# A change to a kernel

A Trainium2 kernel in raw Bass. Each change is traced through the code before it is run; then its result is given, and at the end why.

## The inputs

From the reference program:

~~~python
D_MODEL = 1024
BATCH = 1
SEQ = 1024
DEPTH = 1
DEC_BATCH = 8
DEC_SEQ = 1
PAST_LEN = 4096
PAGE_SIZE = 128
MLA_HEADS = 8
Q_LORA = 384
KV_LORA = 256
QK_NOPE = 64
QK_ROPE = 32
V_HEAD = 64
Q_BLOCK = 128
RET_HEADS = 4
RET_DK = 128
RET_DV = 256
RET_CHUNK = 128
PEER_HEADS = 8
N_KEYS = 128
N_EXPERTS = N_KEYS * N_KEYS
PEER_DQ = 256
PEER_TOPK = 16
PEER_BLOCK = 128
ROPE_BASE = 10000.0
EPS = 1e-6
IN_WIDTH = Q_LORA + KV_LORA + QK_ROPE + 2 * RET_HEADS * RET_DK + 2 * RET_HEADS * RET_DV + 2 * D_MODEL
kernel_name = 'hybrid_mla_retention_peer_step'
_drawn_inputs = setup_inputs
def setup_inputs(seed: int = 0) -> dict:
    key = jax.random.key(seed)
    ks = jax.random.split(key, 24)
    f32 = jnp.float32
    n_pages = PAST_LEN // PAGE_SIZE
    n_phys = (DEC_BATCH * n_pages * 5) // 4
    def nrm(k, shape, scale):
        return jax.random.normal(k, shape, f32) * scale
    def gain(k, shape):
        return 1.0 + 0.02 * jax.random.normal(k, shape, f32)
    page_table = jax.random.permutation(ks[5], n_phys)[: DEC_BATCH * n_pages].reshape(DEC_BATCH, n_pages).astype(jnp.int32)
    return {
        'x_prompt': nrm(ks[0], (BATCH, SEQ, D_MODEL), 1.0),
        'x_sample': nrm(ks[1], (DEC_BATCH, DEC_SEQ, D_MODEL), 1.0),
        'cache_ckv': nrm(ks[2], (DEPTH, n_phys, PAGE_SIZE, KV_LORA), 1.0),
        'cache_krope': nrm(ks[3], (DEPTH, n_phys, PAGE_SIZE, QK_ROPE), 1.0),
        'state_ret': nrm(ks[4], (DEPTH, DEC_BATCH, RET_HEADS, RET_DK, RET_DV), RET_DK ** -0.5),
        'page_table': page_table,
        'attn_norm_g': gain(ks[6], (DEPTH, D_MODEL)),
        'w_in': nrm(ks[7], (DEPTH, D_MODEL, IN_WIDTH), D_MODEL ** -0.5),
        'q_norm_g': gain(ks[8], (DEPTH, Q_LORA)),
        'w_uq': nrm(ks[9], (DEPTH, Q_LORA, MLA_HEADS * (QK_NOPE + QK_ROPE)), Q_LORA ** -0.5),
        'kv_norm_g': gain(ks[10], (DEPTH, KV_LORA)),
        'w_uk': nrm(ks[11], (DEPTH, KV_LORA, MLA_HEADS, QK_NOPE), KV_LORA ** -0.5),
        'w_uv': nrm(ks[12], (DEPTH, KV_LORA, MLA_HEADS, V_HEAD), KV_LORA ** -0.5),
        'ret_norm_g': gain(ks[13], (DEPTH, RET_HEADS * RET_DV)),
        'w_oa': nrm(ks[14], (DEPTH, MLA_HEADS * V_HEAD, D_MODEL), (MLA_HEADS * V_HEAD) ** -0.5),
        'w_ob': nrm(ks[15], (DEPTH, RET_HEADS * RET_DV, D_MODEL), (RET_HEADS * RET_DV) ** -0.5),
        'w_out': nrm(ks[16], (DEPTH, D_MODEL, D_MODEL), D_MODEL ** -0.5),
        'ffn_norm_g': gain(ks[17], (DEPTH, D_MODEL)),
        'peer_w_q': nrm(ks[18], (DEPTH, D_MODEL, PEER_HEADS * PEER_DQ), D_MODEL ** -0.5),
        'peer_sub_keys': nrm(ks[19], (DEPTH, 2, PEER_HEADS, N_KEYS, PEER_DQ // 2), (PEER_DQ // 2) ** -0.5),
        'peer_u': nrm(ks[20], (DEPTH, N_EXPERTS, D_MODEL), D_MODEL ** -0.5),
        'peer_v': nrm(ks[21], (DEPTH, N_EXPERTS, D_MODEL), PEER_HEADS ** -0.5),
        'final_norm_g': gain(ks[22], (D_MODEL,)),
    }
def setup_inputs(seed=0):
    import zlib
    import numpy as np
    out = dict(_drawn_inputs(seed))
    spreads = {}
    factors = {'cache_krope': 2.79,
     'q_norm_g': 8.0,
     'kv_norm_g': 2.738,
     'ret_norm_g': 10.425,
     'final_norm_g': 7.679,
     'ffn_norm_g': 4.343}
    for name, (base, spread) in spreads.items():
        noise = np.random.default_rng([zlib.crc32(name.encode()), seed]).standard_normal(out[name].shape)
        drawn = base * np.exp(spread * noise) if base else spread * noise
        out[name] = __import__('jax').numpy.asarray(drawn.astype(out[name].dtype))
    for name, factor in factors.items():
        out[name] = (out[name] * factor).astype(out[name].dtype)
    return out
~~~

## The kernel

This version passes the check below. Parts that the changes do not touch are left out, as marked.

~~~python
from contextlib import ExitStack
import numpy as np
import concourse.bass as bass
from concourse import mybir
ALU = mybir.AluOpType
ACT = mybir.ActivationFunctionType
F32 = mybir.dt.float32
I32 = mybir.dt.int32
U32 = mybir.dt.uint32
AX = mybir.AxisListType.X
ds = bass.ds
P = 128
EPS = 1e-6
ROPE_BASE = 10000.0
TOPK = 16
NEG = -1e30
# ... lines 17 to 21 left out
        self.sem, self.per = sem, per
    def wait(self, eng, t, k=None):
        value = t * self.per + (self.per if k is None else k)
        if isinstance(value, int) and value <= 0:
            return
        eng.wait_ge(self.sem, value)
class Link:
    def __init__(self, sem):
        self.sem, self.k = sem, 0
# ... lines 31 to 34 left out
    def mark(self, ins):
        ins.then_inc(self.sem, 1)
        self.k += 1
# ... lines 38 to 40 left out
    def __init__(self, filled, drained, order, banks, blocks, before=None):
        self.filled, self.drained, self.banks, self.before, self.blocks = filled, drained, banks, before, blocks
        self.at, self.fills, self.total, fills = {}, {}, 0, 0
# ... lines 44 to 49 left out
    def bank(self, t, name, i=0):
        return self.banks[self.at[t, name][i] % len(self.banks)]
# ... lines 52 to 60 left out
    def wait_drained(self, eng, t, name, i=0):
        if t >= 0:
            eng.wait_ge(self.drained, self.at[t, name][i] + 1)
def program(nc, a, out, const):
    _, SEQ, D = a["x_prompt"].shape
    NB = a["x_sample"].shape[0]
    _, NPHYS, PAGE, KVL = a["cache_ckv"].shape
    ROPE = a["cache_krope"].shape[3]
    _, _, RH, RDK, RDV = a["state_ret"].shape
    NPAGES = a["page_table"].shape[1]
# ... lines 71 to 74 left out
    _, _, PH, NK, PD = a["peer_sub_keys"].shape
    assert PAGE == P and NK == P and PD == P and RDK == P and D == 1024 and NB == 8
    HD = NOPE + ROPE
    T = SEQ // P
    KC = D // P
    QC = QL // P
    SCALE = float(HD) ** -0.5
# ... lines 82 to 88 left out
    BW = 512
# ... lines 90 to 93 left out
    for name, w, at, width in (("rg", w_in, O_RG, D), ("ob", w_ob, 0, D), ("oa", w_oa, 0, D), ("gate", w_in, O_GA, 2 * D),
                               ("out", w_out, 0, D), ("wq", w_q, 0, 2 * PH * PD)):
        stream += [(name, w, at + c, BW) for c in range(0, width, BW)]
    count = {}
    for name, _, _, _ in stream:
        count[name] = count.get(name, 0) + 1
    WSLOTS = 4
    KPS = 2
# ... lines 102 to 107 left out
        for i, (name, w, c, wd) in enumerate(b for b in stream if b[0] == part):
# ... lines 109 to 111 left out
    def used_through(t, name, i):
        return sum(load_at[t, name, i])
    with ExitStack() as ctx:
        def sb(name, words, dt=F32):
            return ctx.enter_context(nc.sbuf_tensor(name, [P, words], dt))
        def sem(name):
            return ctx.enter_context(nc.semaphore(name))
        def signal(name, per=1):
            return Signal(sem(name), per)
        def grid(ap, n):
            return ap.rearrange("p (a b) -> p a b", a=n)
        ident = sb("ident", P)
# ... lines 124 to 140 left out
        KV = sb("KV", max(NH * SEQ, NPAGES * KVL) + max(T * NH * VH, NPAGES * ROPE + 3072))
        VAT = max(NH * SEQ, NPAGES * KVL)
# ... lines 143 to 146 left out
        wbuf = sb("wbuf", WSLOTS * KPS * BW)
        px = sb("px", D)
# ... lines 149 to 151 left out
        pg = [sb(f"pg{i}", P) for i in range(2)]
# ... lines 153 to 157 left out
        WK = sb("WK", max(4 * D, NPAGES * P) + 8)
# ... lines 159 to 163 left out
        oa = WK[:, 3 * D:4 * D]
        rqk = WK[:, 3 * D:4 * D]
        rqt, rqd, rkt, kd = (WK[:, i * 512:(i + 1) * 512] for i in range(4))
        at = WK[:, 3 * D:3 * D + 512]
        wide = sb("wide", 2 * D)
        t2, oret = wide[:, 0:D], wide[:, D:2 * D]
        qb = sb("qb", NH * HD)
# ... lines 171 to 178 left out
        ssq = sb("ssq", 2 * PH)
# ... lines 180 to 187 left out
        i0, i1 = sb("i0", P), sb("i1", P)
        gs = sb("gs", 2 * PH)
# ... lines 190 to 207 left out
        p_owner = decay_t[0:NB, 0:P]
        p_rank = decay_t[0:TOPK, P:2 * P]
        p_sel = decay_t[:, 2 * P:2 * P + NB + TOPK]
        p_tmp = decay_t[:, 3 * P:4 * P]
        p_idf, p_wt, p_dots, p_ga, p_gb, p_coef = (q_decay[:, i * PH:(i + 1) * PH] for i in range(6))
        p_selc = q_decay[:, P:P + PH * NB]
        p_id = pe_id[T % 2][:, 0:PH]
        p_x = t2
        p_u = [rows[:, i * D:(i + 1) * D] for i in range(4)] + [WK[:, i * D:(i + 1) * D] for i in range(4)]
        p_v = [KV[:, i * D:(i + 1) * D] for i in range(7)] + [xt[:, :]]
        PS = ctx.enter_context(nc.psum_tensor("PS", [P, 8 * 512], F32))
        bank = [PS[:, i * 512:(i + 1) * 512] for i in range(8)]
# ... lines 220 to 227 left out
        w_used = sem("w_used")
# ... lines 229 to 245 left out
        A = Jobs(sem("act_filled"), sem("act_drained"), a_order, bank[0:3], blocks)
        DJ = Jobs(sem("dve_filled"), sem("dve_drained"),
# ... lines 248 to 253 left out
        AS = Jobs(sem("s_act_filled"), sem("s_act_drained"), [(0, n, c) for n, c in s_names], bank[0:2], blocks, A)
        DS = Jobs(sem("s_dve_filled"), sem("s_dve_drained"), [(0, "out", 2), (0, "pscore", 4)], [PS[:, 4 * 512:6 * 512]],
# ... lines 256 to 275 left out
        q_rstd_in = signal("q_rstd_in")
# ... lines 277 to 282 stand in the diff
        pdl = Link(sem("expert_steps"))
# ... lines 284 to 286 left out
        v_pe_used = signal("v_pe_used")
        v_dve_used = signal("v_dve_used")
        NPAIR = PH * TOPK
# ... lines 290 to 298 left out
        pe_before = [sum(on_pe[:n]) for n in range(T * NPAIR + 1)]
        dve_before = [n - pe_before[n] for n in range(T * NPAIR + 1)]
# ... lines 301 to 337 left out
        s_zero = sem("s_zero")
# ... lines 339 to 348 stand in the diff
        s_max = signal("s_max")
# ... lines 350 to 364 left out
        p_built = sem("p_built")
        p_spread = sem("p_spread")
# ... lines 367 to 373 stand in the diff
        p_summed = sem("p_summed")
        block = ctx.enter_context(nc.Block())
        def sp_blocks(sp, t, name):
            for i in range(count[name]):
                n0, k = load_at[t, name, i]
                for n in range(n0, n0 + k):
                    _, _, w, k0, kn, c, wd = loads[n]
                    if n >= WSLOTS:
                        sp.wait_ge(w_used, n + 1 - WSLOTS)
                    at = (n % WSLOTS) * KPS * BW
# ... lines 384 to 395 left out
        def sp_front(sp, t, sample=False):
# ... lines 397 to 420 left out
        def sp_store_y(sp, t, n=P):
            y_ready.wait(sp, t)
            dst = (out["y_p"][0][ds(t * P, P), :] if n == P else out["y_s"].rearrange("b s d -> (b s) d"))
# ... lines 424 to 434 left out
        def s_state_buf(b):
            at_ = VAT + NPAGES * ROPE + b % 3 * RH * RDV
            return KV[:, at_:at_ + RH * RDV]
        def sp_sample(sp):
            pv_done.wait(sp, T - 1)
            def load_state(b):
                sp.dma_start(s_state_buf(b).rearrange("p (h e) -> p h e", h=RH),
                             a["state_ret"][0][ds(b, 1)].rearrange("o h d e -> d (o h) e")).then_inc(s_state_in[b % 3], 16)
            def load_pages(g):
                _, numbers = nc.values_load_multi_w_load_instructions(
                    pages_reg[0:1, 4 * g:4 * g + 4], engines=[mybir.EngineType.SP], min_val=0, max_val=NPHYS - 1)
                if g >= PAGE_SLOTS:
                    sp.wait_ge(s_pv.sem, g - PAGE_SLOTS + 1)
                for k, page in enumerate(numbers):
                    sp.dma_start(page_at(g)[:, k * KVL:(k + 1) * KVL],
                                 a["cache_ckv"][0][ds(page, 1)].rearrange("o p c -> (o p) c")).then_inc(s_pages[g % PAGE_SLOTS], 16)
# ... lines 451 to 457 stand in the diff
                if b + 2 < NB:
# ... lines 459 to 479 left out
        def _(sp):
# ... lines 481 to 517 left out
        def pool_gathers(pool):
            for i, (kind, n) in enumerate(turns):
                t, m = divmod(n, NPAIR)
                if kind == "u" and m == 0:
                    chosen.wait(pool, t)
# ... lines 523 to 527 left out
        def _(pool):
            nc.gpsimd.memset(state[:, :], 0.0).then_inc(zeroed, 1)
# ... lines 530 to 539 stand in the diff
                return min(pairs, (i + 1) * pairs // FRONT_YIELDS)
            done = 0
# ... lines 542 to 562 left out
        def transposes(J, t, pe, name, i, chunks, n=P, m=P):
# ... lines 564 to 568 left out
        def pe_block(pe, J, t, name, i, lhs, bnk=None):
            n0, slots = load_at[t, name, i]
            tj = 0 if t == T else t
            if bnk is None:
                J.may_fill(pe, tj, name, i)
                bnk = J.bank(tj, name, i)[:, 0:loads[n0][6]]
            for n in range(n0, n0 + slots):
# ... lines 576 to 582 stand in the diff
                if slots == 4 and n == n0 + 1:
                    yield name
            yield name
        def pe_linA(pe, t):
            J, tj = (AS, 0) if t == T else (A, t)
# ... lines 588 to 603 left out
        def pe_front(pe, t, sample=False):
            J, DD = (AS, DS) if sample else (A, DJ)
# ... lines 606 to 730 left out
                        last = nc.tensor.matmul(DD.bank(tj, "pscore", i)[:, (2 * c + k) * P:(2 * c + k + 1) * P],
                                                WK[:, q * P:(q + 1) * P], keys_t[:, g * P:(g + 1) * P], start=True, stop=True)
# ... lines 733 to 872 left out
        def pe_experts(pe):
            for step in range(STEPS):
                n = step - LAG
                if n >= 0 and on_pe[n]:
# ... lines 877 to 885 left out
                    last.then_inc(v_pe_used.sem, 1)
# ... lines 887 to 889 left out
        def _(pe):
# ... lines 891 to 894 left out
            pe.wait_ge(KJ.drained, 4)
            pe.sem_inc(keys_read, 1)
            for _ in pe_linA(pe, 0):
                pass
            experts = pe_experts(pe)
            beside(pe_front(pe, 0), experts, 0)
# ... lines 901 to 921 stand in the diff
            if load_at[t, name, i][1] == 4:
                yield name
            act.wait_ge(w_used, used_through(t, name, i))
            emit(J.bank(tj, name, i)).then_inc(J.drained, 1)
            yield name
# ... lines 927 to 935 stand in the diff
            for k in range(count):
                g = count * i + k
                last = nc.scalar.activation(dst[:, g * P:(g + 1) * P], b[:, k * P:(k + 1) * P], ACT.Copy,
                                            scale=gain[:, g:g + 1])
            last.then_inc(J.drained, 1)
        def act_x_load(act, t):
            A.wait_drained(act, t - 1, "wq", 3)
# ... lines 943 to 945 left out
            else:
                act.dma_start(xload, a["x_prompt"][0][ds(t * P, P), :]).then_inc(x_in.sem, 16)
        def act_linA(act, t):
            J, tj = (AS, 0) if t == T else (A, t)
            for i in range(2):
                act_gained(act, J, tj, "xT", i, xt, attn_gain_t)
            yield "xT"
# ... lines 953 to 972 stand in the diff
            def gained(name, i, dst, gain, count=4):
                act_gained(act, J, tj, name, i, dst, gain, count)
            gained("qlT", 0, t2, q_gain_t, QC)
            act_drain(act, J, tj, "ckT", 0, lambda b: nc.scalar.activation(t2[:, 3 * P:5 * P], b[:, 0:2 * P], ACT.Copy))
            yield "lat"
            if not sample:
                act_drain(act, J, tj, "knat", 0, lambda b: nc.scalar.activation(
                    knat[:, :].rearrange("p (h d) -> p h d", h=NH)[:, :, 0:NOPE], b.rearrange("p (h d) -> p h d", h=NH), ACT.Copy))
                act_drain(act, J, tj, "value", 0, lambda b: nc.scalar.activation(
                    KV[:, ds(t * (NH * VH) + VAT, NH * VH)], b, ACT.Copy))
            for i in range(NU):
                if i == 1:
                    act_drain(act, J, tj, "rqT", 0, lambda b: nc.scalar.activation(rqt, b, ACT.Copy))
                    if not sample:
# ... lines 987 to 993 stand in the diff
                    last = nc.scalar.activation(junk[:, h * RDV:(h + 1) * RDV],
                                                oret[:, h * RDV:(h + 1) * RDV], ACT.Square,
                                                bias=rstat[:, RH + h:RH + h + 1], accum_out=rstat[:, 2 * RH + h:2 * RH + h + 1])
                last.then_inc(ret_squares.sem, 1)
            def normed():
                ret_rstd.wait(act, t)
                for h in range(RH):
                    nc.scalar.activation(oret[:, h * RDV:(h + 1) * RDV], oret[:, h * RDV:(h + 1) * RDV], ACT.Identity,
                                         bias=rstat[:, RH + h:RH + h + 1],
                                         scale=rstat[:, 3 * RH + h:3 * RH + h + 1]).then_inc(ret_normed.sem, 1)
# ... lines 1004 to 1012 left out
            else:
                yield "reto"
                for i in range(2):
                    J.wait_filled(act, tj, "reto", i)
                    for h in (2 * i, 2 * i + 1):
                        last = nc.scalar.activation(oret[:, h * RDV:(h + 1) * RDV],
                                                    J.bank(tj, "reto", i)[:, (h % 2) * RDV:(h % 2 + 1) * RDV], ACT.Copy,
                                                    accum_out=rstat[:, h:h + 1])
# ... lines 1021 to 1035 left out
                for h in range(NH):
                    max_ready.wait(act, t, h + 1)
                    w = (t + 1) * P
                    nc.scalar.activation(sc[h % 2][:, 0:w], sc[h % 2][:, 0:w], ACT.Exp, bias=nmx[:, h:h + 1], scale=SCALE,
                                         accum_out=sums[:, h:h + 1]).then_inc(probs_ready.sem, 1)
                    for i in range(groups):
                        w = min(512, (t + 1) * P - i * 512)
                        act_drain(act, J, tj, "probT", groups * h + i,
                                  lambda b: nc.scalar.activation(pt[:, i * 512:i * 512 + w], b[:, 0:w], ACT.Copy))
                    yield "head"
                    yield next(branch)
            if sample:
                yield from act_branch(act, J, t, tj)
# ... lines 1049 to 1062 stand in the diff
            yield "x2"
            DD = DS if sample else DJ
            def turned(i):
                act_drain(act, J, tj, "pqT", i, lambda b: nc.scalar.activation(WK[:, 4 * i * P:4 * (i + 1) * P], b, ACT.Copy))
            def scored(i):
                act_drain(act, DD, tj, "pscore", i, lambda b: nc.scalar.activation(
                    wide.rearrange("p (c g k) -> p c g k", c=2, g=PH)[:, :, 2 * i:2 * i + 2],
                    b[:, 0:4 * P].rearrange("p (c g k) -> p c g k", c=2, g=2), ACT.Copy))
            for i in range(4):
                if i > 0:
                    turned(i - 1)
                yield "wq"
                act.wait_ge(w_used, used_through(t, "wq", i))
# ... lines 1076 to 1085 stand in the diff
            if not sample:
                act_x_load(act, t + 1)
            turned(3)
            yield "pqT"
            scored(3)
            yield "top"
# ... lines 1092 to 1098 stand in the diff
            yield "end"
        junk = WK[:, 3 * D:4 * D]
        def act_sample(act):
            act_drain(act, AS, 0, "qnT", 0, lambda b: nc.scalar.activation(psq[0:NOPE, 0:NH * NB], b[0:NOPE, 0:NH * NB], ACT.Copy))
            AS.wait_filled(act, 0, "qrT")
# ... lines 1104 to 1106 left out
            last.then_inc(AS.drained, 1)
# ... lines 1108 to 1111 left out
            for i in range(4):
                act_drain(act, AS, 0, "ukT", i, lambda b: nc.scalar.activation(ukt[0:NOPE, 4 * i * P:4 * (i + 1) * P], b[0:NOPE, :], ACT.Copy))
# ... lines 1114 to 1123 left out
            for h in range(RH):
                last = nc.scalar.activation(oret[0:NB, h * RDV:(h + 1) * RDV],
                                            bank[6 if h < 2 else 2][0:NB, (h % 2) * RDV:(h % 2 + 1) * RDV], ACT.Copy,
                                            accum_out=rstat[0:NB, h:h + 1])
            last.then_inc(s_ret_sum, 1)
        def act_sample_attention(act):
# ... lines 1130 to 1135 left out
            def exponents(b):
                s_nm.wait(act, b)
                s_pt.wait(act, b - 1)
                nc.scalar.activation(WK[:, 0:D], PS[:, scores_at(b):scores_at(b) + 2 * 512], ACT.Exp, bias=nmx[:, 0:1], scale=SCALE,
                                     accum_out=sums[:, 0:1]).then_inc(s_exp.sem, 1)
                s_diff.wait(act, b)
                nc.scalar.activation(pnew4.rearrange("p (j m) -> p j m", j=4), drow.unsqueeze(1).broadcast_to([1, 4, 32]), ACT.Exp,
                                     scale=SCALE).then_inc(s_exp.sem, 1)
            def scaled(b):
                s_pv_new.wait(act, b)
                s_weight.wait(act, b)
                nc.scalar.activation(o_sc, bank[6][:, 0:KVL], ACT.Copy, scale=sums[:, 1:2]).then_inc(s_osc.sem, 1)
            def turned_out(b):
                s_ot_filled.wait(act, b)
                nc.scalar.activation(ota.rearrange("p (c b) -> p c b", b=NB)[:, :, b], bank[6][:, 400:400 + 2 * NH],
                                     ACT.Copy).then_inc(s_ota.sem, 1)
            def load_ropes(g):
                if g >= NB * NCH:
                    return
                _, numbers = nc.values_load_multi_w_load_instructions(
                    pages_reg[0:1, 4 * g:4 * g + 4], engines=[mybir.EngineType.Activation], min_val=0, max_val=NPHYS - 1)
# ... lines 1157 to 1163 stand in the diff
            for b in range(NB):
                for c in range(NCH):
# ... lines 1166 to 1173 left out
        V = nc.vector
# ... lines 1175 to 1182 left out
        def spread(ap, n, width):
            return ap.unsqueeze(2).broadcast_to([P, n, width])
# ... lines 1185 to 1218 left out
        def dve_front(dve, t, sample=False):
            J, DD = (AS, DS) if sample else (A, DJ)
            tj = 0 if sample else t
            link = fd
            xin = xr[t % 2]
# ... lines 1224 to 1275 left out
            else:
# ... lines 1277 to 1289 left out
                for h in range(RH):
                    hs = slice(h * RDV, (h + 1) * RDV)
                    ins = V.scalar_tensor_tensor(out=state[:, hs], in0=state[:, hs], scalar=const["chunk_decay"][h],
# ... lines 1293 to 1307 left out
            if not sample:
                for h in range(NH):
# ... lines 1310 to 1315 left out
                    V.tensor_tensor_reduce(out=sc[h % 2][:, 0:w], in0=DD.bank(tj, "score", h)[:, 0:w], in1=maskb[:, 0:w],
                                           scale=1.0, scalar=NEG * 2, op0=ALU.add, op1=ALU.max,
                                           accum_out=mx[:, h:h + 1]).then_inc(DD.drained, 1)
# ... lines 1319 to 1341 left out
            link.mark(V.scalar_tensor_tensor(out=oa, in0=WK[:, 0:D], scalar=1.0, in1=oa, op0=ALU.add, op1=ALU.mult))
            link(dve, V.scalar_tensor_tensor(out=oret[:, :], in0=WK[:, D:2 * D], scalar=1.0, in1=oret[:, :], op0=ALU.add, op1=ALU.mult))
            V.tensor_tensor(oa, oa, oret[:, :], ALU.add).then_inc(merged.sem, 1)
            yield "merge"
# ... lines 1346 to 1354 stand in the diff
                                             op1=ALU.add, accum_out=stat[:, 3:4]))
            link(dve, V.tensor_scalar(stat[:, 3:4], stat[:, 3:4], 1.0 / D, EPS, ALU.mult, ALU.add))
            r = rsqrt(dve, link, stat[:, 3:4], 1, nr)
            V.scalar_tensor_tensor(out=xn2, in0=xin[:, :], scalar=r, in1=ffn_gain[:, :], op0=ALU.mult,
                                   op1=ALU.mult).then_inc(x2_normed.sem, 1)
            yield "x2"
            def choose(i, part):
                groups = [c * PH + 2 * i + k for c in range(2) for k in range(2)]
                if part == 0:
                    DD.wait_drained(dve, tj, "pscore", i)
# ... lines 1365 to 1370 stand in the diff
                for part in range(2):
                    choose(i, part)
                    yield "wq"
            J.wait_drained(dve, tj, "wq", 3)
# ... lines 1375 to 1388 left out
            for i in range(2):
                half = sv[:, i * PH * TOPK:(i + 1) * PH * TOPK].rearrange("p (h k) -> p h k", h=PH)
# ... lines 1391 to 1406 left out
            gw, eid = pg[t % 2], pe_id[t % 2]
# ... lines 1408 to 1418 left out
            for which, (op, edges, table, dst) in enumerate(((ALU.is_ge, starts16, dif3, i0), (ALU.is_equal, iota16, sif3[1], i1))):
# ... lines 1420 to 1428 left out
                link(dve, V.tensor_tensor(oh.rearrange("p (s a) -> p s a", s=P), spread(tf[:, :], P, TOPK),
                                          over(edges[:, :], P, TOPK), op))
                yield "linA"
                link(dve, V.tensor_tensor(oh4, oh4, table.unsqueeze(2).broadcast_to([P, PH, TOPK, TOPK]), ALU.mult))
# ... lines 1433 to 1444 stand in the diff
            A.wait_filled(dve, t, "probT", prob_groups(t) * (h + 1) - 1)
        def dve_sample_ret(dve):
            AS.wait_drained(dve, 0, "rqT")
            AS.wait_drained(dve, 0, "qrT")
# ... lines 1449 to 1454 left out
            V.tensor_copy(sel4[:, 32:P].rearrange("p (j m) -> p j m", j=3),
                          sel4[:, 0:32].unsqueeze(1).broadcast_to([P, 3, 32])).then_inc(s_setup, 1)
# ... lines 1457 to 1465 left out
            for b in range(NB):
# ... lines 1467 to 1470 left out
                for h in range(RH):
                    hs = slice(h * RDV, (h + 1) * RDV)
                    last = V.scalar_tensor_tensor(out=s_state_buf(b)[:, hs], in0=s_state_buf(b)[:, hs], scalar=const["gamma"][h],
                                                  in1=PS[:, 4 * 512 + h * RDV:4 * 512 + (h + 1) * RDV], op0=ALU.mult, op1=ALU.add)
                last.then_inc(s_state_new.sem, 1)
                yield "ret"
        def dve_sample(dve):
            link = fd
# ... lines 1479 to 1486 stand in the diff
            def half_max(b, i):
                s_sc_filled.wait(dve, b, 4 * (i + 1))
                at_ = scores_at(b) + i * 512
                link.mark(V.tensor_reduce(nr[:, i:i + 1], PS[:, at_:at_ + 512], AX, ALU.max))
# ... lines 1491 to 1494 left out
            def row_maxima(b):
                s_mrow.wait(dve, b)
                link(dve, V.tensor_reduce(rowm, bank[6][0:1, 256:256 + P].rearrange("p (j m) -> p m j", j=4), AX, ALU.max))
                V.tensor_tensor(rowm4.rearrange("p (j m) -> p j m", j=4), rowm.unsqueeze(1).broadcast_to([1, 4, 32]),
                                snew.unsqueeze(1).broadcast_to([1, 4, 32]), ALU.max).then_inc(s_rowm.sem, 1)
# ... lines 1500 to 1532 left out
        def dve_experts(dve):
            link = pdl
            for step in range(STEPS):
                if step < T * NPAIR:
                    g, k = divmod(step, TOPK)
                    wait_row(dve, "u", step)
                    row, at_ = row_slot("u", step), g % 2 * TOPK + k
                    V.tensor_tensor_reduce(out=row, in0=row, in1=px[:, :], scale=1.0, scalar=0.0, op0=ALU.mult,
                                           op1=ALU.add, accum_out=dots[:, at_:at_ + 1]).then_inc(u_used.sem, 1)
# ... lines 1542 to 1547 left out
                if step % TOPK == 1 and TOPK < step <= T * NPAIR + 1:
                    g = step // TOPK - 1
# ... lines 1550 to 1555 stand in the diff
                    V.scalar_tensor_tensor(out=c, in0=ga_[:, :], scalar=0.5, in1=pg[t % 2][:, h * TOPK:(h + 1) * TOPK],
                                           op0=ALU.mult, op1=ALU.mult).then_inc(coefs_ready.sem, 1)
                n = step - LAG
                if n >= 0 and not on_pe[n]:
# ... lines 1560 to 1562 left out
                    wait_row(dve, "v", n)
# ... lines 1564 to 1571 stand in the diff
                    yield "rows"
        def dve_finish(dve, t):
            y = xr[t % 2]
            v_dve_used.wait(dve, 0, dve_before[(t + 1) * NPAIR])
            v_pe_used.wait(dve, 0, pe_before[(t + 1) * NPAIR])
            for c in range(2):
                h = slice(c * 512, (c + 1) * 512)
                pdl.mark(V.tensor_tensor(y[:, h], y[:, h], bank[3 + 4 * c], ALU.add))
            pdl.join(dve)
            for c in range(2):
                h = slice(c * 512, (c + 1) * 512)
                V.tensor_tensor_reduce(out=bank[3 + 4 * c], in0=y[:, h], in1=y[:, h], scale=1.0, scalar=0.0, op0=ALU.mult,
                                       op1=ALU.add, accum_out=fin[:, c:c + 1]).then_inc(sums_read.sem, 1)
            sums_read.wait(dve, t)
            dve_final_norm(dve, pdl, y, P)
# ... lines 1587 to 1605 stand in the diff
                link.mark(V.tensor_tensor_reduce(out=p_u[h], in0=p_u[h], in1=p_x[:, :], scale=1.0, scalar=0.0, op0=ALU.mult,
                                                 op1=ALU.add, accum_out=p_dots[:, h:h + 1]))
# ... lines 1608 to 1612 left out
            link(dve, V.scalar_tensor_tensor(out=p_coef, in0=p_gb, scalar=1.0, in1=p_dots, op0=ALU.add, op1=ALU.mult))
            link(dve, V.scalar_tensor_tensor(out=p_coef, in0=p_coef, scalar=0.5, in1=p_wt, op0=ALU.mult, op1=ALU.mult))
# ... lines 1615 to 1624 stand in the diff
        def dve_final_norm(dve, link, y, n):
            link(dve, V.tensor_tensor(fin[0:n, 0:1], fin[0:n, 0:1], fin[0:n, 1:2], ALU.add))
# ... lines 1627 to 1630 left out
        def dve_commit(dve, t):
            x2_normed.wait(dve, t)
            u_used.wait(dve, t - 1)
            V.tensor_copy(px[:, :], xn2).then_inc(committed.sem, 1)
            committed.wait(dve, t)
# ... lines 1636 to 1652 left out
        def _(act):
            act.wait_ge(const_in, 16 * CONST_LOADS)
            for i in range(4):
                KJ.wait_filled(act, 0, "keys", i)
                nc.scalar.activation(keys_t[:, 4 * i * P:4 * (i + 1) * P], KJ.bank(0, "keys", i), ACT.Copy).then_inc(KJ.drained, 1)
            for _ in act_linA(act, 0):
                pass
            experts = act_experts(act)
            beside(act_front(act, 0), experts, 0)
# ... lines 1662 to 1669 stand in the diff
        def _(dve):
# ... lines 1671 to 1684 left out
            V.memset(oret, 0.0).then_inc(s_zero, 1)
# ... lines 1686 to 1689 left out
        assert checkpoints[:third] == checkpoints[third:2 * third] == checkpoints[2 * third:]
# ... lines 1691 to 1697 stand in the diff
LIN_A_YIELDS = ("xT",) + ("linA",) * 12
# ... lines 1699 to 1729 left out
def kernel(**inputs):
# ... lines 1731 to 1740 left out
    _, seq, d = inputs["x_prompt"].shape
    nb = inputs["x_sample"].shape[0]
    _, _, page, kvl = inputs["cache_ckv"].shape
    rope = inputs["cache_krope"].shape[3]
    _, _, rh, rdk, rdv = inputs["state_ret"].shape
# ... lines 1746 to 1753 left out
    out = {n: nc.dram_tensor(f"out_{n}_dram", s, _mybir.dt.from_np(_np.dtype("float32")), kind="ExternalOutput").ap()
           for n, s in outs.items()}
# ... lines 1756 to 1758 left out
~~~

## The check

Each version is built for the chip and then run in the instruction-level simulator with its race detector on. The run must end, and the outputs must be finite and agree with the reference within bounds. A version can fail by a data race, a semaphore race, a deadlock, NaN or inf, wrong values, a read of memory that it has not written, or a refusal by the build. The simulator fills memory that was never written with NaN and refuses most reads of bytes that still belong to an earlier tile.

## Change 1, to the kernel above

~~~diff
--- before.py
+++ after.py
@@ -277,6 +277,7 @@
         top_shifted = signal("top_shifted")
         top_exp = signal("top_exp")
         chosen = signal("chosen")
+        weighted = signal("weighted")
         committed = signal("committed")
         ckv_stored = sem("ckv_stored")
         fd = Link(sem("front_steps"))
@@ -339,10 +340,11 @@
         s_ret_sum = sem("s_ret_sum")
         s_setup = sem("s_setup")
         s_flat = sem("s_flat")
+        s_out = sem("s_out")
+        s_wq = sem("s_wq")
         s_staged = signal("s_staged")
         NCH = NPAGES // 4
         s_pages = [sem(f"s_pages{i}") for i in range(PAGE_SLOTS)]
-        s_kropes = [sem(f"s_kropes{i}") for i in range(PAGE_SLOTS)]
         s_new_filled = signal("s_new_filled")
         s_turned = signal("s_turned", NCH)
         s_sc_filled = signal("s_sc_filled", NCH)
@@ -367,7 +369,7 @@
         p_ids = sem("p_ids")
         p_rows_out = sem("p_rows_out")
         p_u_in = [sem(f"p_u_arrived{h}") for h in range(PH)]
-        p_v_in = sem("p_v_arrived")
+        p_v_in = [sem(f"p_v_arrived{h}") for h in range(PH)]
         p_gelu_in = sem("p_gelu_in")
         p_tanh = sem("p_tanh")
         p_coefs = sem("p_coefs")
@@ -451,7 +453,7 @@
                 if g < NCH:
                     for k, page in enumerate(numbers):
                         sp.dma_start(krope_at(g)[:, k * ROPE:(k + 1) * ROPE],
-                                     a["cache_krope"][0][ds(page, 1)].rearrange("o p c -> (o p) c")).then_inc(s_kropes[g % PAGE_SLOTS], 16)
+                                     a["cache_krope"][0][ds(page, 1)].rearrange("o p c -> (o p) c")).then_inc(s_pages[g % PAGE_SLOTS], 16)
             for b in range(2):
                 load_state(b)
             for b in range(NB):
@@ -530,10 +532,13 @@
             pool.wait_ge(keys_read, 1)
             pool_gathers(pool)
             pool.wait_ge(p_ids, 1)
-            for table, places in ((a["peer_u"][0], p_u), (a["peer_v"][0], p_v)):
+            committed.wait(pool, T)
+            v_pe_used.wait(pool, 0, pe_before[T * NPAIR])
+            v_dve_used.wait(pool, 0, dve_before[T * NPAIR])
+            for table, places, arrived in ((a["peer_u"][0], p_u, p_u_in), (a["peer_v"][0], p_v, p_v_in)):
                 for h in range(PH):
                     pool.indirect_dma_start(places[h], None, table, bass.IndirectOffsetOnAxis(ap=p_id[:, h:h + 1], axis=0)
-                                            ).then_inc(p_u_in[h] if places is p_u else p_v_in, 16)
+                                            ).then_inc(arrived[h], 16)
         checkpoints = []
         def dealt(i, pairs, shares):
             if shares is None:
@@ -576,7 +581,14 @@
                 _, _, _, k0, kn, _, wd = loads[n]
                 at = (n % WSLOTS) * KPS * BW
                 pe.wait_ge(w_in_s[n % WSLOTS], 16 * (n // WSLOTS + 1))
-                for j in range(kn):
+                if t == T:
+                    w4 = wd // 4
+                    for j in range(kn):
+                        for q in range(4):
+                            last = nc.tensor.matmul(bnk[32 * q:32 * (q + 1), 0:w4], lhs[:, (k0 + j) * P:(k0 + j) * P + 32],
+                                                    wbuf[:, at + j * wd + q * w4:at + j * wd + (q + 1) * w4],
+                                                    start=(k0 + j == 0), stop=(n == n0 + slots - 1 and j == kn - 1))
+                for j in range(kn if t < T else 0):
                     last = nc.tensor.matmul(bnk, lhs[:, (k0 + j) * P:(k0 + j + 1) * P], wbuf[:, at + j * wd:at + (j + 1) * wd],
                                             start=(k0 + j == 0), stop=(n == n0 + slots - 1 and j == kn - 1))
                 last.then_inc(w_used, 1)
@@ -901,21 +913,25 @@
             for t in range(1, T):
                 beside(pe_front(pe, t), experts, NPAIR // 2)
             beside(pe_front(pe, T, sample=True), experts, (NPAIR + LAG) // 2, SAMPLE_SHARES)
+            AS.wait_drained(pe, 0, "wq", 3)
+            AS.wait_drained(pe, 0, "pqT", 3)
+            DS.wait_drained(pe, 0, "pscore", 3)
+            pe.wait_ge(p_built, 2)
+            nc.tensor.transpose(bank[0][:, 0:NB], p_owner, ident[0:NB, 0:NB])
+            nc.tensor.transpose(bank[0][:, NB:NB + TOPK], p_rank, ident[0:TOPK, 0:TOPK])
+            chosen.wait(pe, T)
+            nc.tensor.matmul(bank[0][:, P:2 * P], p_owner, i0[0:NB, :], start=True, stop=True).then_inc(p_spread, 1)
             committed.wait(pe, T)
-            pe.wait_ge(p_built, 2)
-            nc.tensor.transpose(bank[3][:, 0:NB], p_owner, ident[0:NB, 0:NB])
-            nc.tensor.transpose(bank[3][:, NB:NB + TOPK], p_rank, ident[0:TOPK, 0:TOPK])
-            nc.tensor.matmul(bank[3][:, P:2 * P], p_owner, i0[0:NB, :], start=True, stop=True)
-            nc.tensor.matmul(bank[3][:, 2 * P:3 * P], p_owner, pg[T % 2][0:NB, :], start=True, stop=True)
             for c in range(2):
-                last = nc.tensor.matmul(bank[6 + c], p_owner, px[0:NB, c * 512:(c + 1) * 512], start=True, stop=True)
+                last = nc.tensor.matmul(bank[1 + c], p_owner, px[0:NB, c * 512:(c + 1) * 512], start=True, stop=True)
             last.then_inc(p_spread, 1)
+            weighted.wait(pe, T)
+            nc.tensor.matmul(bank[0][:, 2 * P:3 * P], p_owner, pg[T % 2][0:NB, :], start=True, stop=True).then_inc(p_spread, 1)
             pe.wait_ge(p_coefs, 1)
-            pe.wait_ge(p_rows_out, 1)
-            pe.wait_ge(p_v_in, 16 * PH)
             for h in range(PH):
+                pe.wait_ge(p_v_in[h], 16)
                 for c in range(2):
-                    last = nc.tensor.matmul(bank[6 + c][0:NB, :], p_selc[:, h * NB:(h + 1) * NB], p_v[h][:, c * 512:(c + 1) * 512],
+                    last = nc.tensor.matmul(bank[4 + c][0:NB, :], p_selc[:, h * NB:(h + 1) * NB], p_v[h][:, c * 512:(c + 1) * 512],
                                             start=(h == 0), stop=(h == PH - 1))
             last.then_inc(p_summed, 1)
         def act_block(act, J, t, tj, name, i, emit):
@@ -927,9 +943,13 @@
         def act_drain(act, J, tj, name, i, emit):
             J.wait_filled(act, tj, name, i)
             emit(J.bank(tj, name, i)).then_inc(J.drained, 1)
-        copy = nc.scalar.copy
-        def act_copy(dst, scale=1.0):
-            return lambda b: nc.scalar.activation(dst, b, ACT.Copy, scale=scale)
+        def act_into(dst, at_, b, wd, t, func=ACT.Copy, scale=1.0):
+            if t < T:
+                return nc.scalar.activation(dst[:, at_:at_ + wd], b[:, 0:wd], func, scale=scale)
+            w4 = wd // 4
+            for q in range(4):
+                last = nc.scalar.activation(dst[0:NB, at_ + q * w4:at_ + (q + 1) * w4], b[32 * q:32 * q + NB, 0:w4], func, scale=scale)
+            return last
         def act_gained(act, J, tj, name, i, dst, gain, count=4):
             J.wait_filled(act, tj, name, i)
             b = J.bank(tj, name, i)
@@ -953,20 +973,20 @@
             for i in range(NA):
                 wd = stream[i][3]
                 yield from act_block(act, J, t, tj, "linA", i,
-                                     lambda b: nc.scalar.activation(z[:, i * BW:i * BW + wd], b[:, 0:wd], ACT.Copy))
+                                     lambda b: act_into(z, i * BW, b, wd, t))
         def act_branch(act, J, t, tj):
             for i in range(2):
                 yield "rg"
                 act.wait_ge(w_used, used_through(t, "rg", i))
                 b = J.bank(tj, "rg", i)
-                nc.scalar.activation(z[:, i * BW:(i + 1) * BW], b[:, 0:BW], ACT.Tanh, scale=0.5)
-                nc.scalar.activation(z[:, D + i * BW:D + (i + 1) * BW], b[:, 0:BW], ACT.Copy).then_inc(J.drained, 1)
+                act_into(z, i * BW, b, BW, t, ACT.Tanh, 0.5)
+                act_into(z, D + i * BW, b, BW, t).then_inc(J.drained, 1)
                 yield "rg"
             for i in range(2):
                 act_gained(act, J, tj, "bT", i, t2, ret_gain_t)
             for i in range(2):
                 yield from act_block(act, J, t, tj, "ob", i,
-                                     lambda b: nc.scalar.activation(oret[:, i * BW:(i + 1) * BW], b[:, 0:BW], ACT.Copy))
+                                     lambda b: act_into(oret, i * BW, b, BW, t))
         def act_front(act, t, sample=False):
             J = AS if sample else A
             tj = 0 if sample else t
@@ -987,7 +1007,7 @@
                         act_drain(act, J, tj, "rkT", 0, lambda b: nc.scalar.activation(rkt, b, ACT.Copy, scale=float(RDK) ** -0.5))
                 wd = stream[NA + i][3]
                 yield from act_block(act, J, t, tj, "uq", i,
-                                     lambda b: nc.scalar.activation(qb[:, i * BW:i * BW + wd], b[:, 0:wd], ACT.Copy))
+                                     lambda b: act_into(qb, i * BW, b, wd, t))
             def squares():
                 ret_negmean.wait(act, t)
                 for h in range(RH):
@@ -1049,14 +1069,18 @@
             act_drain(act, J, tj, "ovT", 0, lambda b: nc.scalar.activation(t2[:, 0:512], b, ACT.Copy))
             for i in range(2):
                 yield from act_block(act, J, t, tj, "oa", i,
-                                     lambda b: nc.scalar.activation(oa[:, i * 512:(i + 1) * 512], b, ACT.Copy))
+                                     lambda b: act_into(oa, i * BW, b, BW, t))
             for i in range(4):
                 yield from act_block(act, J, t, tj, "gate", i,
-                                     lambda b: nc.scalar.activation(WK[:, i * BW:(i + 1) * BW], b[:, 0:BW], ACT.Tanh, scale=0.5))
+                                     lambda b: act_into(WK, i * BW, b, BW, t, ACT.Tanh, 0.5))
             for i in range(2):
                 act_drain(act, J, tj, "mT", i, lambda b: nc.scalar.activation(t2[:, 4 * i * P:4 * (i + 1) * P], b, ACT.Copy, scale=0.5))
             yield "merge"
-            for _ in range(4):
+            for i in range(2):
+                yield "out"
+                if sample:
+                    act.wait_ge(w_used, used_through(t, "out", i))
+                    act_into(WK, i * BW, DS.bank(0, "out", i), BW, t).then_inc(s_out, 1)
                 yield "out"
             for i in range(2):
                 act_drain(act, J, tj, "x2T", i, lambda b: nc.scalar.activation(xt[:, 4 * i * P:4 * (i + 1) * P], b, ACT.Copy))
@@ -1076,10 +1100,19 @@
                 b = J.bank(tj, "wq", i)
                 if i >= 2:
                     J.wait_drained(act, tj, "wq", i - 2)
-                for k in range(4):
+                if sample:
+                    act_into(z, i * BW, b, BW, t).then_inc(s_wq, 1)
+                    act.wait_ge(s_wq, i + 1)
+                    for k in range(4):
+                        last = nc.scalar.activation(junk[0:NB, (i % 2) * BW + k * P:(i % 2) * BW + (k + 1) * P],
+                                                    z[0:NB, i * BW + k * P:i * BW + (k + 1) * P], ACT.Square,
+                                                    accum_out=ssq[0:NB, 4 * i + k:4 * i + k + 1])
+                    last.then_inc(J.drained, 1)
+                for k in range(0 if sample else 4):
                     nc.scalar.activation(junk[:, (i % 2) * BW + k * P:(i % 2) * BW + (k + 1) * P], b[:, k * P:(k + 1) * P], ACT.Square,
                                          accum_out=ssq[:, 4 * i + k:4 * i + k + 1])
-                nc.scalar.activation(z[:, i * BW:(i + 1) * BW], b[:, 0:BW], ACT.Copy).then_inc(J.drained, 1)
+                if not sample:
+                    nc.scalar.activation(z[:, i * BW:(i + 1) * BW], b[:, 0:BW], ACT.Copy).then_inc(J.drained, 1)
                 if i > 0:
                     scored(i - 1)
                 yield "wq"
@@ -1092,7 +1125,7 @@
             yield "top"
             gw = pg[t % 2]
             for i, at_ in enumerate(LIN_A_YIELDS if sample else act_linA(act, t + 1)):
-                if i == 11:
+                if i == 9:
                     top_shifted.wait(act, t)
                     nc.scalar.activation(gw[:, :], gw[:, :], ACT.Exp).then_inc(top_exp.sem, 1)
                 yield at_
@@ -1157,7 +1190,7 @@
                 s_turned.wait(act, 0, g - PAGE_SLOTS + 1)
                 for k, page in enumerate(numbers):
                     act.dma_start(krope_at(g)[:, k * ROPE:(k + 1) * ROPE],
-                                  a["cache_krope"][0][ds(page, 1)].rearrange("o p c -> (o p) c")).then_inc(s_kropes[g % PAGE_SLOTS], 16)
+                                  a["cache_krope"][0][ds(page, 1)].rearrange("o p c -> (o p) c")).then_inc(s_pages[g % PAGE_SLOTS], 16)
             for i in range(3):
                 act.wait_ge(s_state_stored[i], 16 * len(range(i, NB, 3)))
             stage_queries(0)
@@ -1346,9 +1379,13 @@
             for i in range(2):
                 yield "out"
                 xr_in.wait(dve, t)
-                dve.wait_ge(w_used, used_through(t, "out", i))
-                V.tensor_tensor(xin[:, i * 512:(i + 1) * 512], DD.bank(tj, "out", i)[:, 0:512], xin[:, i * 512:(i + 1) * 512],
-                                ALU.add).then_inc(DD.drained, 1)
+                half = slice(i * 512, (i + 1) * 512)
+                if sample:
+                    dve.wait_ge(s_out, i + 1)
+                    V.tensor_tensor(xin[0:NB, half], WK[0:NB, half], xin[0:NB, half], ALU.add).then_inc(DD.drained, 1)
+                else:
+                    dve.wait_ge(w_used, used_through(t, "out", i))
+                    V.tensor_tensor(xin[:, half], DD.bank(tj, "out", i)[:, 0:512], xin[:, half], ALU.add).then_inc(DD.drained, 1)
                 yield "out"
             DD.wait_drained(dve, tj, "out", 1)
             link(dve, V.tensor_tensor_reduce(out=WK[:, 0:D], in0=xin[:, :], in1=xin[:, :], scale=1.0, scalar=0.0, op0=ALU.mult,
@@ -1365,6 +1402,11 @@
                 for f in ("max", "index") if part == 0 else ("replace", "second", "second index"):
                     top_step(link, f, wide, P, sv, si, groups)
                     link.join(dve)
+            if sample:
+                V.tensor_copy(p_owner.rearrange("p (b k) -> p b k", b=NB),
+                              ident[0:NB, 0:NB].unsqueeze(2).broadcast_to([NB, NB, TOPK])).then_inc(p_built, 1)
+                V.tensor_copy(p_rank.rearrange("p (b k) -> p b k", b=NB),
+                              ident[0:TOPK, 0:TOPK].unsqueeze(1).broadcast_to([TOPK, NB, TOPK])).then_inc(p_built, 1)
             for i in range(4):
                 yield "wq"
             for i in range(2):
@@ -1433,12 +1475,12 @@
                 yield "linA"
                 link(dve, V.tensor_reduce(dst[:, :], oh.rearrange("p (s a) -> p s a", s=P), AX, ALU.add))
             link(dve, V.scalar_tensor_tensor(out=i0[:, :], in0=i0[:, :], scalar=float(NK), in1=i1[:, :], op0=ALU.mult, op1=ALU.add))
-            link.mark(V.tensor_copy(eid[:, :], i0[:, :]))
+            V.tensor_copy(eid[:, :], i0[:, :]).then_inc(chosen.sem, 1)
             top_exp.wait(dve, t)
             link(dve, V.tensor_reduce(gs[:, 0:PH], gw[:, :].rearrange("p (h k) -> p h k", h=PH), AX, ALU.add))
             link(dve, V.reciprocal(gs[:, PH:2 * PH], gs[:, 0:PH]))
             V.tensor_tensor(gw[:, :].rearrange("p (h k) -> p h k", h=PH), gw[:, :].rearrange("p (h k) -> p h k", h=PH),
-                            spread(gs[:, PH:2 * PH], PH, TOPK), ALU.mult).then_inc(chosen.sem, 1)
+                            spread(gs[:, PH:2 * PH], PH, TOPK), ALU.mult).then_inc(weighted.sem, 1)
             yield "linA"
             yield "end"
         def A_job_read(dve, t, h):
@@ -1479,8 +1521,7 @@
             def turn(g):
                 if g >= NB * NCH:
                     return
-                dve.wait_ge(s_pages[g % PAGE_SLOTS], 4 * 16 * (g // PAGE_SLOTS + 1))
-                dve.wait_ge(s_kropes[g % PAGE_SLOTS], 4 * 16 * (g // PAGE_SLOTS + 1))
+                dve.wait_ge(s_pages[g % PAGE_SLOTS], 8 * 16 * (g // PAGE_SLOTS + 1))
                 s_sc_filled.wait(dve, 0, g - 1)
                 V.transpose(turned[g % 2][:, 0:4 * KVL], page_at(g))
                 V.transpose(turned[g % 2][:, 4 * KVL:4 * KVL + P], krope_at(g)).then_inc(s_turned.sem, 1)
@@ -1550,6 +1591,7 @@
                     t, h = divmod(g, PH)
                     d, c = (x[:, g % 2 * TOPK:(g % 2 + 1) * TOPK] for x in (dots, gcoef))
                     gelu_tanh.wait(dve, 0, g + 1)
+                    weighted.wait(dve, t)
                     link(dve, V.scalar_tensor_tensor(out=ga_[:, :], in0=gb_[:, :], scalar=1.0, in1=d, op0=ALU.add, op1=ALU.mult))
                     diag_ready.wait(dve, 0, pe_before[max(g - 1, 0) * TOPK])
                     v_dve_used.wait(dve, 0, dve_before[max(g - 1, 0) * TOPK])
@@ -1564,8 +1606,6 @@
                     v_dve_used.wait(dve, 0, dve_before[n])
                     V.scalar_tensor_tensor(out=y[:, :], in0=row_slot("v", n), scalar=gcoef[:, g % 2 * TOPK + k:g % 2 * TOPK + k + 1],
                                            in1=y[:, :], op0=ALU.mult, op1=ALU.add).then_inc(v_dve_used.sem, 1)
-                if n >= 0 and n % NPAIR == NPAIR - 1 and n + 1 == T * NPAIR:
-                    dve_finish(dve, n // NPAIR)
                 if n >= NPAIR and n % NPAIR == 0:
                     dve_finish(dve, n // NPAIR - 1)
                 if step % 2:
@@ -1587,19 +1627,18 @@
         def dve_experts_sample(dve):
             link = pdl
             y = xr[T % 2]
-            V.tensor_copy(p_owner.rearrange("p (b k) -> p b k", b=NB),
-                          ident[0:NB, 0:NB].unsqueeze(2).broadcast_to([NB, NB, TOPK])).then_inc(p_built, 1)
-            V.tensor_copy(p_rank.rearrange("p (b k) -> p b k", b=NB),
-                          ident[0:TOPK, 0:TOPK].unsqueeze(1).broadcast_to([TOPK, NB, TOPK])).then_inc(p_built, 1)
-            dve.wait_ge(p_spread, 1)
-            link(dve, V.tensor_copy(p_sel, bank[3][:, 0:NB + TOPK]))
-            for at_, dst in ((P, p_idf), (2 * P, p_wt)):
+            def ranked(at_, dst):
                 link(dve, V.tensor_tensor(p_tmp.rearrange("p (h k) -> p h k", h=PH),
-                                          bank[3][:, at_:at_ + P].rearrange("p (h k) -> p h k", h=PH),
+                                          bank[0][:, at_:at_ + P].rearrange("p (h k) -> p h k", h=PH),
                                           over(p_sel[:, NB:NB + TOPK], PH, TOPK), ALU.mult))
                 link(dve, V.tensor_reduce(dst, p_tmp.rearrange("p (h k) -> p h k", h=PH), AX, ALU.add))
-                if dst is p_idf:
-                    V.tensor_copy(p_id, p_idf).then_inc(p_ids, 1)
+            dve.wait_ge(p_spread, 1)
+            link(dve, V.tensor_copy(p_sel, bank[0][:, 0:NB + TOPK]))
+            ranked(P, p_idf)
+            V.tensor_copy(p_id, p_idf).then_inc(p_ids, 1)
+            dve.wait_ge(p_spread, 3)
+            ranked(2 * P, p_wt)
+            dve_finish(dve, T - 1)
             dve.wait_ge(p_rows_out, 1)
             for h in range(PH):
                 dve.wait_ge(p_u_in[h], 16)
@@ -1615,10 +1654,10 @@
             V.tensor_tensor(p_selc.rearrange("p (h b) -> p h b", h=PH), over(p_sel[:, 0:NB], PH, NB),
                             spread(p_coef, PH, NB), ALU.mult).then_inc(p_coefs, 1)
             dve.wait_ge(p_summed, 1)
-            link(dve, V.tensor_tensor(y[0:NB, :], y[0:NB, :], PS[0:NB, 6 * 512:8 * 512], ALU.add))
+            link(dve, V.tensor_tensor(y[0:NB, :], y[0:NB, :], PS[0:NB, 4 * 512:6 * 512], ALU.add))
             for c in range(2):
                 h = slice(c * 512, (c + 1) * 512)
-                link.mark(V.tensor_tensor_reduce(out=bank[6 + c][0:NB, :], in0=y[0:NB, h], in1=y[0:NB, h], scale=1.0, scalar=0.0,
+                link.mark(V.tensor_tensor_reduce(out=bank[4 + c][0:NB, :], in0=y[0:NB, h], in1=y[0:NB, h], scale=1.0, scalar=0.0,
                                                  op0=ALU.mult, op1=ALU.add, accum_out=fin[0:NB, c:c + 1]))
             link.join(dve)
             dve_final_norm(dve, link, y, NB)
@@ -1662,8 +1701,8 @@
             for t in range(1, T):
                 beside(act_front(act, t), experts, NPAIR // 2)
             beside(act_front(act, T, sample=True), experts, (NPAIR + LAG) // 2, SAMPLE_SHARES)
-            act.wait_ge(p_spread, 1)
-            nc.scalar.activation(p_x[:, :], PS[:, 6 * 512:8 * 512], ACT.Copy).then_inc(p_rows_out, 1)
+            act.wait_ge(p_spread, 2)
+            nc.scalar.activation(p_x[:, :], PS[:, 512:3 * 512], ACT.Copy).then_inc(p_rows_out, 1)
             act.wait_ge(p_gelu_in, 1)
             nc.scalar.activation(p_gb, p_ga, ACT.Tanh, scale=GELU_C).then_inc(p_tanh, 1)
         @block.vector
@@ -1691,7 +1730,7 @@
 FRONT_YIELDS = 64
 SAMPLE_YIELDS = 128
 SAMPLE_SHARES = ((14, 17), (65, 35), (32, 13), (17, 9))
-LAST_ON_DVE, LAST_ON_PE = (52, 65), (65, 74)
+LAST_ON_DVE, LAST_ON_PE = (52, 52), (65, 74)
 PAGE_SLOTS = 14
 CORNER = ((0, 1, 16, 0), (1, 3, 8, 16), (4, 4, 4, 40), (8, 8, 1, 56))
 NCAND = 64
~~~

### Trace

**1. The diff, hunk by hunk.**
- New signals `weighted`, `s_out`, `s_wq`. `s_kropes` goes, and rope DMAs count on `s_pages`. `p_v_in` becomes eight semaphores.
- Pool waits for `committed`, `v_pe_used` and `v_dve_used` before the sample gathers.
- `pe_block` at `t == T` splits each block into four 32-partition column tiles.
- PE tail: banks 3, 6, 7 become 0, 1, 2 and 4, 5; `p_spread` rises in three steps.
- `act_into` replaces the full-width drains for linA, rg, ob, uq, oa, gate, out and wq. Sample "out" passes through WK, and sample wq squares read z.
- The top exponent moves from index 11 to 9.
- DVE: sample "out" add, earlier `p_owner`/`p_rank`, `chosen` split from `weighted`, one page wait, `dve_finish(T - 1)` moved, `ranked`.
- `LAST_ON_DVE` becomes `(52, 52)`.

**2. Column-tiled blocks.** For `wd = 512`, `w4 = 128`; q = 0..3 write `bnk[0:32]`, `[32:64]`, `[64:96]`, `[96:128]`, columns 0:128. Stationary is 128 rows by 32 columns, moving 128 by 128. Do four `start=True` matmuls in one bank clear each other? The Trainium skill's PSUM page makes the zero region a bank by the quadrants written, and each q has its own. Over k the chain sets `start` only at `k0 + j == 0`, so each quadrant accumulates its own sum. Starts at 0/32/64/96 match the column-tile rule, and different column tiles may share a bank. `last` is q = 3 of the last j; matmuls complete in program order, so `w_used` covers all four.

**3. Drains match the fills?** `act_into` reads `b[32*q:32*q + NB, 0:w4]` into columns `at_ + q*w4`. For q = 3, i = 1 that is partitions 96..103 into columns 896..1023, the right place. Every stream name printed (rg, ob, oa, gate, out, wq), plus linA and uq, has a converted reader. The increment sits on the fourth activation of a FIFO engine. Narrow widths: linA's 2720 columns break as five of 512 and one of 160, and uq's 768 as 512 + 256; all divide by 4.

**4. Rows 8..127.** z, qb, oa, WK and oret now keep prompt data there. Are they ever unwritten? The prompt tiles wrote z, qb, oa and WK on all partitions, and oret as well, so nothing is NaN from fresh memory. Tail matmuls take `i0[0:NB, :]`, `px[0:NB, ...]` and `pg[T % 2][0:NB, :]`, so stale rows do not enter the outputs. Stationary columns 8..31 were read by the old 128-column matmul also, and the transposes that write them are not altered.

**5. Sample "out".** PE fills DS bank 4. ACT waits `used_through(t, "out", i)`, writes `WK[0:NB, i*512...]`, raises `s_out`. Is DVE still reading gates in WK? ACT drained mT first, mT needs `merged`, and `merged` follows the linked gate products. DVE waits `s_out >= i + 1`, adds, then increments `DD.drained`, so PE's refill for i = 1 follows ACT's read through DVE. The later `out=WK[:, 0:D]` follows the drained wait. Four yields remain four.

**6. Sample wq.** ACT writes z, raises `s_wq`, waits i + 1, then squares `z[0:NB, ...]`. That wait covers the same-engine read. `J.drained` rises once per block, on the last square. The junk half for i = 2 is guarded by `J.wait_drained(act, tj, "wq", i - 2)`.

**7. Page semaphore.** Four page and four rope DMAs give 8 × 16 = 128 per group. For g = 0, DVE waits 128; for g = 14, 256. Could g = 14's increments fill g = 0's wait? Ropes wait `s_turned` through group 0, and pages wait for `s_pv` of group 0. `s_turned` is raised by a transpose issued after the 128 wait, and PV use comes after that group's loads. Early increments cannot substitute.

**8. Gathers.** `p_u` covers rows and WK, `p_v` covers `KV[:, 0:7168]` and xt. `committed` T implies `u_used`; the v waits free rows. `p_ids` follows `p_spread` 1, which follows `AS`/`DS` drains, so WK's pqT, xt's wq reads and the attention's KV reads are past. State buffers start at VAT = 8192, clear of 7168. Each `p_v[h]` has its own 16-wait before its matmul.

**9. `chosen` and `weighted`.** Pool needs only eid, written by the op that now raises `chosen`. Prompt pg is read after `weighted.wait(dve, t)`; the raise is earlier in the same queue, a tile before its experts. `p_id` overwrites eid at T after PE's `chosen` wait and `p_spread`, which orders the two writes. The move to index 9: DVE's `top_shifted` line is among those left out. The visible one-hot loop, its two or more yields per pass and the final yield suggest it lies before index 9, but this is not proved.

**10. Tail banks.** PE waits pqT 3, wq 3 and pscore 3 drained before banks 0, 4 and 5 are reused. Bank 2 had the retention sums; ACT read them before `s_ret_sum`, early in the sample front. ACT's p_x reads banks 1 and 2 at `p_spread` 2. Its target t2 was score space, read by DVE before `chosen`. `p_summed` accumulates in banks 4 and 5, touched by nobody else then. `dve_finish` reads banks 3 and 7, which PE no longer writes.

**11. Bank 0 after `p_spread` 1.** DVE then runs `V.tensor_copy(p_sel, bank[0][:, 0:NB + TOPK])` and `ranked(P, p_idf)` over columns 128..255. PE goes on: two matmuls in banks 1 and 2, then `weighted.wait(pe, T)` and a write to `bank[0][:, 2 * P:3 * P]`. Does anything hold that write until DVE's reads end? `weighted` and `committed` are raised before `dve_experts_sample`, since DVE waits `p_spread` 3 inside it. So nothing orders them. The bytes are disjoint (0:24 and 128:256 against 256:384), but the PSUM page counts bank by quadrant, and a PE write beside a VectorE read there is a collision. In time, PE first streams two 512-column fp32 products and DVE reads about 150 columns, so actual overlap is unlikely. A detector by bytes sees none; one by unordered bank accesses would object.

**12. Moved finish.** `dve_finish(T - 1)` waits for all v steps; PE issued its share before its tail, and DVE its own earlier in the same queue, so no cycle. `fin` is then reused by the sample norm on the same queue, after links. How `LAST_ON_DVE` is used is left out; `dve_before` and `pe_before` are computed from one table, so counts stay consistent.

**13. Weighing.** Values, semaphores and shapes close. The one open place is step 11, bank 0 shared by a PE write and DVE reads with no wait between; it fails only if bank conflicts are judged by order rather than by bytes or actual time. The seen timing favours no overlap. The riskiest new data path, WK for "out", closes at `dve.wait_ge(s_out, i + 1)`. The forecast is a pass, with a race in bank 0 as the chief alternative.

Verdict before the run: it passes the check (chance of passing: 62 in 100).

### Result

The version failed with a data race.

~~~text
PsumBankConflict: PSUM bank conflict (core 0): DVE READ(PS) and the earlier PE WRITE(PS) both use PSUM bank 0, partitions 0-31, and nothing orders them: the earlier instruction is PE instruction #7760 and engine DVE is only synchronized with PE instructions through #7757.
Prior Instruction I-24921 :  PE Matmult wait:S[weighted]>=9 out=[dt.float32@PS_set+256:[[4096, 128], [1, 128]]] in=[dt.float32@pg0_set:[[128, 8], [1, 128]], dt.float32@decay_t_set:[[512, 8], [1, 128]]] start_tensor_calc=True stop_tensor_calc=True tile_size=(32, 128) tile_position=(0, 0)  update:S[p_spread]++1
Current Instruction I-41172 : DVE TensorCopy wait:S[p_spread]>=1 out=[dt.float32@decay_t_set+256:[[512, 128], [1, 24]]] in=[dt.float32@PS_set:[[4096, 128], [1, 24]]]  update:S[expert_steps]++1
~~~

## Trying a fix

Step 11 found it: PE #7760 is the `p_owner`/`pg` product at offset 256 in bank 0, and the `p_sel` copy orders DVE only through #7757. `p_ids`, raised after DVE's linked bank 0 reads, can hold #7760 back and keep the early gathers.

~~~diff
--- before.py
+++ after.py
@@ -927,4 +927,5 @@
             last.then_inc(p_spread, 1)
             weighted.wait(pe, T)
+            pe.wait_ge(p_ids, 1)
             nc.tensor.matmul(bank[0][:, 2 * P:3 * P], p_owner, pg[T % 2][0:NB, :], start=True, stop=True).then_inc(p_spread, 1)
             pe.wait_ge(p_coefs, 1)
~~~

The `p_sel` copy and the product in `ranked(P, p_idf)` both end before `p_ids` rises, so the weight matmul now follows every bank 0 read of the first stage. No cycle arises: `p_ids` needs only `p_spread` 1, and DVE asks for 3 afterwards. No increment or count changes. What remains is a later fault hidden by this one, in the gathers, the moved `dve_finish` or the left-out lines; a pass is likely. Chance of passing: 83 in 100.

The patched version passed the check.

The run confirms that the order missing in step 11 was the fault; the patched version was not run on a chip. The patch cures it, for the write now waits for DVE's reads. It asks a little more than that: `p_ids` also covers the reduction and the `p_id` copy. The hold is needed only until DVE's last bank 0 read of that stage, the product in `ranked(P, p_idf)`, has ended. The call of `Link` is among the lines left out, so that `link(dve, ...)` waits for the instruction it marks is not proved by the printed lines; the run without a race agrees with it.

## Why change 1 failed

The deciding rule is the Trainium skill's PSUM page: guard by bank and quadrant, not by address. Before the change a single `last.then_inc(p_spread, 1)` followed all the spread products, so DVE read their bank only when PE had finished with it. On a chip, accesses that overlap in time give a `PSUM_COLLISION` error and mostly wrong read data; whether these would coincide was not run.

The trace in hindsight. Step 11 found the exact pair, stated that nothing orders it, and cited the bank-by-quadrant rule. It then discounted it with "actual overlap is unlikely", and step 13 forecast a pass. The time estimate was the error: the race detector asks whether accesses are ordered, so overlap in time was not the question. Step 13's "Values, semaphores and shapes close" was false of the semaphores, though its next sentence names step 11 as open.

Step 9's placing of `top_shifted` before index 9 rests on lines left out; the patched version's pass shows that no deadlock came of it, but the printed lines do not prove the place. Step 8's "State buffers start at VAT = 8192" is wrong: `s_state_buf` adds `NPAGES * ROPE`, so they start at 9216; they are still clear of 7168. Step 4's "now keep prompt data there" is too broad: `exponents` in the sample attention writes `WK[:, 0:D]` on all partitions. Those rows have been written all the same, so its conclusion about fresh memory stands.

To carry over. When one completion signal over several matmuls into a PSUM bank is split into earlier ones, check that every later matmul into that bank and quadrant waits for the reads that the earlier signal releases, even at other columns.
